# A change to a kernel

A Trainium2 kernel in raw Bass. Each change is traced through the code before it is run; then its result is given, and at the end why.

## The inputs

From the reference program:

~~~python
D_MODEL = 1024
BATCH = 1
SEQ = 1024
DEPTH = 1
ATT_HEADS = 8
ATT_KV_HEADS = 2
ATT_HEAD_DIM = 64
ATT_WIDTH = ATT_HEADS * ATT_HEAD_DIM
WINDOW = 128
ATT_BLOCK = 128
N_BUCKETS = 32
MAX_DISTANCE = 128
ML_HEADS = 4
ML_DQK = 64
ML_DV = 128
ML_WIDTH = ML_HEADS * ML_DV
ML_CHUNK = 64
CONV_K = 4
D_MIX = ATT_WIDTH + ML_WIDTH
IN_SPLITS = [ATT_WIDTH, ATT_KV_HEADS * ATT_HEAD_DIM, ATT_KV_HEADS * ATT_HEAD_DIM,
             ML_HEADS * ML_DQK, ML_HEADS * ML_DQK, ML_WIDTH, ML_WIDTH, ML_HEADS, ML_HEADS]
N_IN = sum(IN_SPLITS)
SPLIT_POINTS = [int(v) for v in np.cumsum(IN_SPLITS)[:-1]]
N_GROUPS = 4
EXPERTS_PER_GROUP = 4
N_EXPERTS = N_GROUPS * EXPERTS_PER_GROUP
TOP_K = 2
D_FF_EXPERT = 512
EPS = 1e-6
kernel_name = "hymba_swa_mlstm_hier_moe"
_drawn_inputs = setup_inputs
def setup_inputs(seed: int = 0) -> dict:
    key = jax.random.key(seed)
    ks = jax.random.split(key, 20)
    f32 = jnp.float32
    nrm = lambda k, shape, s: jax.random.normal(k, shape, f32) * s
    gate_b = jnp.concatenate([
        nrm(ks[9], (DEPTH, ML_HEADS), 0.1),
        jnp.linspace(3.0, 6.0, ML_HEADS, dtype=f32)[None, :] + nrm(ks[10], (DEPTH, ML_HEADS), 0.1)], axis=-1)
    return {
        "x": nrm(ks[0], (BATCH, SEQ, D_MODEL), 1.0),
        "rel_bias": nrm(ks[1], (N_BUCKETS, ATT_HEADS), 0.5),
        "norm_mix_g": 1.0 + nrm(ks[2], (DEPTH, D_MODEL), 0.02),
        "w_in": nrm(ks[3], (DEPTH, D_MODEL, N_IN), D_MODEL ** -0.5),
        "q_norm_g": 1.0 + nrm(ks[4], (DEPTH, ATT_HEAD_DIM), 0.02),
        "k_norm_g": 1.0 + nrm(ks[5], (DEPTH, ATT_HEAD_DIM), 0.02),
        "attn_sink": nrm(ks[6], (DEPTH, ATT_HEADS), 0.5),
        "conv_w": nrm(ks[7], (DEPTH, CONV_K, 2 * ML_HEADS * ML_DQK), CONV_K ** -0.5),
        "conv_b": nrm(ks[8], (DEPTH, 2 * ML_HEADS * ML_DQK), 0.02),
        "gate_b": gate_b,
        "mlstm_norm_g": 1.0 + nrm(ks[11], (DEPTH, ML_WIDTH), 0.02),
        "w_out": nrm(ks[12], (DEPTH, D_MIX, D_MODEL), D_MIX ** -0.5),
        "norm_ffn_g": 1.0 + nrm(ks[13], (DEPTH, D_MODEL), 0.02),
        "w_router_group": nrm(ks[14], (DEPTH, D_MODEL, N_GROUPS), D_MODEL ** -0.5),
        "b_router_group": nrm(ks[15], (DEPTH, N_GROUPS), 0.01),
        "w_router_expert": nrm(ks[16], (DEPTH, D_MODEL, N_EXPERTS), D_MODEL ** -0.5),
        "b_router_expert": nrm(ks[17], (DEPTH, N_EXPERTS), 0.01),
        "w_gate": nrm(ks[18], (DEPTH, N_EXPERTS, D_MODEL, D_FF_EXPERT), D_MODEL ** -0.5),
        "w_up": nrm(jax.random.fold_in(ks[18], 1), (DEPTH, N_EXPERTS, D_MODEL, D_FF_EXPERT), D_MODEL ** -0.5),
        "w_down": nrm(ks[19], (DEPTH, N_EXPERTS, D_FF_EXPERT, D_MODEL), D_FF_EXPERT ** -0.5),
    }
def setup_inputs(seed=0):
    import zlib
    import numpy as np
    out = dict(_drawn_inputs(seed))
    spreads = {}
    factors = {'q_norm_g': 6.43,
     'k_norm_g': 6.996,
     'attn_sink': 64.0,
     'conv_b': 2.866,
     'mlstm_norm_g': 10.103,
     'b_router_group': 62.3,
     'b_router_expert': 14.593,
     'norm_ffn_g': 3.235}
    for name, (base, spread) in spreads.items():
        noise = np.random.default_rng([zlib.crc32(name.encode()), seed]).standard_normal(out[name].shape)
        drawn = base * np.exp(spread * noise) if base else spread * noise
        out[name] = __import__('jax').numpy.asarray(drawn.astype(out[name].dtype))
    for name, factor in factors.items():
        out[name] = (out[name] * factor).astype(out[name].dtype)
    return out
~~~

## The kernel

This version passes the check below. Parts that the changes do not touch are left out, as marked.

~~~python
import concourse.bass as bass
from concourse import mybir
from contextlib import ExitStack
def hymba_layer_program(nc, x, rel_bias, norm_mix_g, w_in, q_norm_g, k_norm_g, attn_sink, conv_w, conv_b,
                        gate_b, mlstm_norm_g, w_out, norm_ffn_g, w_router_group, b_router_group,
                        w_router_expert, b_router_expert, w_gate, w_up, w_down, bucket_onehot, out):
    F32 = mybir.dt.float32
    I32 = mybir.dt.int32
    U32 = mybir.dt.uint32
    F32R = mybir.dt.float32r
    ALU = mybir.AluOpType
    ACT = mybir.ActivationFunctionType
    AX = mybir.AxisListType.X
    P = 128
    S, D = x.shape[1], x.shape[2]
    TILES = S // P
    KC = D // P
# ... lines 18 to 20 left out
    AW = HEADS * HD
    KVW = KVH * HD
    MH = gate_b.shape[1] // 2
# ... lines 24 to 31 left out
    NG = w_router_group.shape[2]
    NE = w_router_expert.shape[2]
    EPG = NE // NG
    FF = w_gate.shape[3]
    FC = FF // P
    HALF = D // 2
    EPS = 1e-6
# ... lines 39 to 45 stand in the diff
    ctx = ExitStack()
    with ctx:
        def sb(name, shape, dt=F32):
            return ctx.enter_context(nc.sbuf_tensor(name, shape, dt))
        def pb(name):
            return ctx.enter_context(nc.psum_tensor(name, [P, 512], F32))
        def sems(names):
            return [ctx.enter_context(nc.semaphore(n)) for n in names.split()]
# ... lines 54 to 60 left out
        NRES = KVG + CH
        PIECES, PW = 3 * FC, 2 * FF
        OUTP = D // P
# ... lines 64 to 67 left out
        hnT = sb("hnT", [P, KC, P])
        h2T = hnT
        wres = sb("w_res", [P, KC * NRES])
        wi = wres[:, :].rearrange("p (k n) -> p k n", k=KC)
        overlaid = ExitStack()
        def sb1(name, shape):
            return overlaid.enter_context(nc.sbuf_tensor(name, shape, F32))
# ... lines 75 to 89 left out
        ident = sb("ident", [P, P])
# ... lines 91 to 109 left out
        warm = sb("warm", [1, 2])
# ... lines 111 to 140 left out
        darg = sb("darg", [P, MH, P])
# ... lines 142 to 157 left out
        desti = sb("desti", [P, TILES, 2], I32)
        xg = hn
        yb = lg[:, :, :].rearrange("p a b -> p (a b)")
        NI = MAXT + 2
# ... lines 162 to 167 stand in the diff
        slot = [*pieces_of(wres, 6), slot_b[:, 0:PW], junk, gffn[:, :], xin[:, 0, :], xin[:, 1, :], h2[:, :]]
        slot_in = [*pieces_of(bias[:, :, :].rearrange("p h k -> p (h k)"), 2), h2[:, :], junk] * 2 + [h2[:, :], junk] * 2
        slot_out = [*pieces_of(wres, 6), gmix[:, :], wres[:, 0:PW]]
        EARLY = TILES - 3
        ints = sb("ints", [P, TCOLS + TILES], I32)
        route_e = sb("route_e", [P, TILES * (NG + 1)])
        iota_f, iota_m = sb("iota_f", [P, TCOLS]), sb("iota_m", [P, NG])
        off_e = sb("off_e", [P, TILES + 1, NE])
        Mall = sqk[:, 0:TILES * NE]
        onesm = kvg[:, 0:P]
        strict = darg[:, 0, :]
        mh = q_sb
        slot_1h = [hn[:, i * P:(i + 1) * P] for i in range(6)]
# ... lines 181 to 187 stand in the diff
                                 "ld_bias st_brow st_h st_ffn st_table st_zero")
        LDX = [ld_x0, ld_x1]
        (pool_const, pe_brow, dve_brow, pe_bias, dve_bias) = sems("pool_const pe_brow dve_brow pe_bias dve_bias")
        (pe_qkT, pe_hnT, pe_s0, pe_s1, pe_kvg, pe_g, pe_pT0, pe_pT1, pe_q, pe_pv0, pe_o, pe_cin, pe_st,
         pe_vm, pe_h, pe_u, pe_om, pe_mixT, pe_y0, pe_y1, pe_h2T, pe_r) = sems(
            "pe_qkT pe_hnT pe_s0 pe_s1 pe_kvg pe_g pe_pT0 pe_pT1 pe_q pe_pv0 pe_o pe_cin pe_st "
            "pe_vm pe_h pe_u pe_om pe_mixT pe_y0 pe_y1 pe_h2T pe_r")
        (act_v, act_qT, act_ssx, act_ln, act_hnT, act_p0, act_g, act_kvg, act_pT0, act_D, act_p1, act_q,
         act_pT1, act_cin, act_vm, act_mixT, act_qk, act_om, act_ssh, act_h2T, act_ssn) = sems(
            "act_v act_qT act_ssx act_ln act_hnT act_p0 act_g act_kvg act_pT0 act_D act_p1 act_q "
            "act_pT1 act_cin act_vm act_mixT act_qk act_om act_ssh act_h2T act_ssn")
        (dve_kg, dve_az, dve_hn, dve_nm0, dve_L0, dve_L1, dve_nm1, dve_ca, dve_hnT, dve_gT, dve_darg, dve_qg,
         dve_pT0, dve_pT1, dve_kw, dve_att, dve_sd, dve_qkn, dve_C, dve_mix, dve_mixT, dve_h,
         dve_h0, dve_hn2, dve_h2T, dve_rl, dve_cy, dve_sqk, dve_hss) = sems(
            "dve_kg dve_az dve_hn dve_nm0 dve_L0 dve_L1 dve_nm1 dve_ca dve_hnT dve_gT dve_darg dve_qg "
            "dve_pT0 dve_pT1 dve_kw dve_att dve_sd dve_qkn dve_C dve_mix dve_mixT dve_h "
            "dve_h0 dve_hn2 dve_h2T dve_rl dve_cy dve_sqk dve_hss")
        (pool_wr, pe_rp, act_rp) = sems("pool_router_pad pe_router_parts act_router_parts")
        (pool_rx, pool_rqk, pool_rhm, pool_rh, dve_const, dve_den) = sems("pool_rx pool_rqk pool_rhm pool_rh dve_const dve_den")
# ... lines 207 to 213 stand in the diff
         dve_mh, dve_mx, dve_hT, dve_y, pool_rowg, dve_wt) = sems(
            "ld_rows ld_gathered st_y act_hi lo_ready_w pe_mx pe_gateup pe_hT pe_down act_silu act_mx act_hT act_y "
            "dve_mh dve_mx dve_hT dve_y pool_rowg dve_wt")
        block = ctx.enter_context(nc.Block())
# ... lines 218 to 222 left out
        def wait(eng, sem, value):
            if not (isinstance(value, int) and value <= 0):
                eng.wait_ge(sem, value)
        class Chain:
            def __init__(self, eng, sem):
                self.eng, self.sem, self.base, self.n, self.start = eng, sem, 0, 0, 0
# ... lines 229 to 231 left out
            def at(self, base):
                self.base, self.n = self.start + base, 0
            def __call__(self, ins):
                self.n += 1
                ins.then_inc(self.sem, 1)
                self.wait(self.sem, self.base + self.n)
        def tiles(eng, body, chain=None, per_tile=0):
            base = 0
            def one(t, u, main, nxt, ahead, at):
# ... lines 241 to 256 left out
        def tiles2(eng, body, chain=None, per_tile=0):
            if chain is not None:
                chain.begin_tiles()
            def one(t, u, first, last):
# ... lines 261 to 276 left out
        def _(sp):
# ... lines 278 to 360 left out
            def load_piece(e, i):
                ei = slice(e, e + 1) if isinstance(e, int) else bass.ds(e, 1)
                dst = slot[i]
                if i < 2 * FC:
                    j, w = i // 2, (wg, wu)[i % 2]
                    dst, src = dst.rearrange("p (k n) -> p k n", k=2), w[ei, :, 2 * j:2 * j + 2, :].rearrange(
# ... lines 367 to 369 left out
                sp.dma_start(dst, src).then_inc(ld_piece[i], 16)
# ... lines 371 to 398 left out
            sp.wait_ge(pe_h2T, TILES)
            sp.wait_ge(st_h2, 16 * TILES)
            load_piece(0, 11)
# ... lines 402 to 410 stand in the diff
            chain = Chain(pool, pool_chain)
            chain(pool.memset(ident[:, :], 0.0))
            chain(pool.affine_select(out=ident[:, :], in_=ident[:, :], compare_op=ALU.not_equal, fill=1.0,
# ... lines 414 to 438 left out
            pool.memset(rows[:, :, 1], 0.0).then_inc(pool_const, 1)
# ... lines 440 to 449 left out
            def pwait(sem, value):
                pool.wait_ge(sem, value)
# ... lines 452 to 458 left out
            def scatter_early():
                pool.wait_ge(st_tab, 16)
                pool.wait_ge(dve_pay, 1)
                for t in range(EARLY):
                    for c in range(2):
                        pool.indirect_dma_start(
                            out=table, out_offset=bass.IndirectOffsetOnAxis(
                                ap=desti[:, t, c:c + 1].bitcast(U32), axis=0),
                            in_=pay[:, t, c, :], in_offset=None).then_inc(st_rows, 16)
# ... lines 468 to 478 left out
            def body2(t, u, first, last):
# ... lines 480 to 482 left out
                    scatter_early()
            tiles2(pool, body2, chain, 1)
            def gather():
# ... lines 486 to 498 stand in the diff
            gather()
            pool.wait_ge(dve_rows, 2)
            pool.wait_ge(pe_mx, 1)
# ... lines 502 to 508 stand in the diff
                pwait(pe_mx, t + 2)
                gather()
                pwait(act_y, t + 1)
# ... lines 512 to 518 stand in the diff
                last = pool.value_load(tabi[0:1, LAST + e:LAST + e + 1] if isinstance(e, int) else
# ... lines 520 to 531 stand in the diff
        def _(act):
            chain = Chain(act, act_chain)
            def cp(dst, src):
                return act.activation(dst, src, ACT.Copy)
            def hn_high(t):
                act.wait_ge(act_hnT, t + 2)
                act.wait_ge(dve_hnT, t + 2)
                cp(mxh[:, :, :], hnT[:, :, :]).then_inc(act_hnh, 1)
            def in_high(i):
                act.wait_ge(ld_piece[i], 16)
                cp(whi[:, i * PW:(i + 1) * PW], slot_in[i]).then_inc(hi0, 1)
            def out_high(i):
                act.wait_ge(ld_piece[i], 32)
                act.wait_ge(pe_om, TILES)
                act.activation(whi[:, i * PW:(i + 1) * PW], slot_out[i], ACT.Copy,
                               scale=gml[:, i - AW // P:i - AW // P + 1] if i >= AW // P else 1.0).then_inc(hi0, 1)
            def mix_high(t, u):
                act.wait_ge(pe_mixT, t + 1)
                for b in range(2):
                    cp(MX[u][0][:, 4 * b:4 * b + 4, :].rearrange("p a b -> p (a b)"), TB[b][:, :]).then_inc(act_mixT, 1)
# ... lines 552 to 562 left out
            def body(t, u, main, nxt, ahead):
                v = 1 - u
                if nxt:
                    act.wait_ge(pe_hnT, t + 2)
                    wait(act, pe_om, t + 1)
                    cp(hnT[:, 0:4, :].rearrange("p a b -> p (a b)"), T0[:, :]).then_inc(act_hnT, 1)
# ... lines 569 to 655 left out
                if nxt:
                    act.wait_ge(pe_om, t + 2)
                    wait(act, dve_mix, t + 1)
                    act.activation(osg, J0[:, :], ACT.Sigmoid).then_inc(act_om, 1)
            tiles(act, body, chain, 1)
            def h2T_half(t):
                act.wait_ge(pe_h2T, t + 1)
                cp(h2T[:, 0:4, :].rearrange("p a b -> p (a b)"), S0[:, :]).then_inc(act_h2T, 1)
            def router_parts(t):
                act.wait_ge(pe_rp, t + 1)
                cp(rpart[:, :], X0[:, 0:P]).then_inc(act_rp, 1)
            def body2(t, u, first, last):
# ... lines 668 to 673 left out
                if not first and not last:
# ... lines 675 to 677 left out
                if last:
                    router_parts(t - 1)
            tiles2(act, body2)
# ... lines 681 to 710 stand in the diff
            for i in range(4):
                split_hi(0, i, None)
            h2T_half(TILES - 1)
            split_hi(0, 4, None)
            router_parts(TILES - 1)
            for i in range(5, 2 * FC):
                split_hi(0, i, None)
            route_exp(TILES - EARLY, 2)
            for i in range(2 * FC, PIECES):
# ... lines 720 to 725 stand in the diff
                split(0, 2)
                hidden_hi(t, 0)
                split(2, 3)
                silu(t, 1)
                split(3, 5)
# ... lines 731 to 738 stand in the diff
                last = act.value_load(tabi[0:1, LAST + e:LAST + e + 1] if isinstance(e, int) else
# ... lines 740 to 746 stand in the diff
                def split(a, b):
                    for i in range(a, b):
                        split_hi(e + 1, i, last)
                tile(last, split)
            tile(inner_tiles(NE - 1), lambda a, b: None)
        @block.tensor
        def _(pe):
            def transposes(src, dst):
# ... lines 755 to 758 left out
                ins.then_inc(dst, 1)
# ... lines 760 to 763 left out
            def project(bank, group, done, main):
                w_h, w_l = (w[:, group * FC * PW:(group + 1) * FC * PW].rearrange("p (k n) -> p k n", k=KC)
                            for w in (whi, wlo))
                for k in range(KC):
                    if not main and k % 2 == 0:
                        pe.wait_ge(lo0, group * FC + k // 2 + 1)
# ... lines 770 to 772 left out
            pe.matmul(X0[0:HEADS, 0:P], rbt[:, 0:HEADS], rbt[:, HEADS:], start=True, stop=True).then_inc(pe_brow, 1)
# ... lines 774 to 778 left out
            def project_out(t, u, half):
# ... lines 780 to 786 left out
                cols = slice(half * HALF, (half + 1) * HALF)
# ... lines 788 to 965 left out
            def late_slots():
                pe.wait_ge(dve_h, TILES)
                n = len(slot_1h)
                for i in range(n):
                    pe.wait_ge(dve_onehot, i + 1)
                    ins = pe.matmul(J1[:, 0:2 * TCOLS], slot_1h[i], col_1h[i], start=(i == 0), stop=(i == n - 1))
                ins.then_inc(pe_late, 1)
# ... lines 973 to 992 left out
            tiles2(pe, body2)
            h2_T(TILES - 1)
            router(TILES - 1)
# ... lines 996 to 1002 stand in the diff
            dn_hi, lo_b = (w[:, 2 * FC * PW:].rearrange("p (c n) -> p c n", c=FC)
                            for w in (whi, wlo))
# ... lines 1005 to 1010 stand in the diff
                if half == 0:
                    wait(pe, dve_hT, 2 * t)
                for c in range(2):
                    ins = pe.transpose((S0, X0)[half][:, c * P:(c + 1) * P],
                                       mh[:, half * HF + c * P:half * HF + (c + 1) * P], ident[:, :])
                ins.then_inc(pe_hT, 1)
            def tile(t, e):
                pe.wait_ge(dve_mx, 2 * t + 2)
                wait(pe, dve_mh, 2 * t)
                for half, bank in enumerate((J0, J1)):
                    cols = slice(half * HF, (half + 1) * HF)
                    for k in range(KC):
                        if half == 0 and k % 2 == 0:
                            for i in (k, k + 1):
                                pe.wait_ge(*lo_ready(e, i))
                        ins = three(bank[:, :], mxh[:, k, :], mxl[:, k, :], gu_hi[:, :, k, cols], lo_a[:, :, k, cols],
                                    k == 0, k == KC - 1)
                        if half == 1 and k % 2 == 1:
                            ins.then_inc(pe_gup, 1)
                        if half == 1 and k == KC - 3:
                            hidden_T(t, 0)
                    if half == 0:
                        ins.then_inc(pe_gup, 1)
                rows_T(t + 1)
                wait(pe, act_y, t)
                wait(pe, dve_y, t)
                for c in range(FC):
                    if c == 1:
                        hidden_T(t, 1)
                    if c % 2 == 0:
                        pe.wait_ge(dve_hT, 2 * t + c // 2 + 1)
                    pe.wait_ge(*lo_ready(e, 2 * FC + c))
                    for half, b in enumerate((S1, O0)):
                        cols = slice(half * HALF, (half + 1) * HALF)
# ... lines 1045 to 1056 stand in the diff
        def _(dve):
            chain = Chain(dve, dve_chain)
            dve.wait_ge(pool_const, 6)
            dve.wait_ge(pe_brow, 1)
            dve.tensor_copy(brow[:, P:2 * P], X0[0:HEADS, 0:P]).then_inc(dve_brow, 1)
            dve.wait_ge(ld_gn, 16)
            chain(dve.tensor_scalar(gmix[:, :], gmix[:, :], float(D) ** 0.5, None, ALU.mult))
# ... lines 1064 to 1071 left out
            new = Space([vm[:, :, :].rearrange("p a b -> p (a b)"), qk[:, :, :].rearrange("p a b -> p (a b)"),
                         hnT[:, :, :].rearrange("p a b -> p (a b)")])
            def tt(out_, a, b, op):
                chain(dve.tensor_tensor(out_, a, b, op))
            def route_constants():
                ids, late_ids = new(TILES), new(TILES - EARLY)
                chain(dve.tensor_copy(iota_f[:, :], ints[:, 0:TCOLS]))
                chain(dve.tensor_scalar(iota_m[:, :], iota_f[:, 0:NG], -1.0e4, None, ALU.add))
                chain(dve.tensor_scalar(strict, tri[:, :], -0.5, None, ALU.is_gt))
                dve.tensor_tensor(strict, strict, ident[:, :], ALU.subtract)
                dve.memset(onesm, 1.0)
                dve.memset(off_e[:, :], 0.0)
                chain(dve.tensor_copy(ids, ints[:, TCOLS:]))
# ... lines 1085 to 1091 stand in the diff
                def bc(self, v, w):
                    return v.unsqueeze(2).to_broadcast([P, self.T, w])
                def first_max(self, vals, w):
                    T_ = self.T
                    mx, idx = new(T_), new(T_)
                    chain(dve.tensor_reduce(mx, vals, AX, ALU.max))
                    oh = new(T_ * w).rearrange("p (t n) -> p t n", n=w)
# ... lines 1099 to 1104 left out
                def groups(self):
                    a, b, T_ = self.a, self.b, self.T
# ... lines 1107 to 1118 left out
                def masks(self):
                    T_ = self.T
                    oh2, m2 = self.first_max(self.e2, EPG)
                    dve.tensor_tensor(route_e[:, T_ * NG:T_ * (NG + 1)], m2, self.m1, ALU.subtract).then_inc(dve_exps, 1)
# ... lines 1123 to 1129 left out
                def weights(self):
                    a, b, T_ = self.a, self.b, self.T
# ... lines 1132 to 1139 left out
                def slots(self):
                    a, b, T_ = self.a, self.b, self.T
# ... lines 1142 to 1162 left out
                def onehots(self, late_ids):
                    T_ = self.T
# ... lines 1165 to 1168 left out
                    for t in range(T_):
                        for c in range(2):
                            i = 2 * t + c
                            col = self.col[:, t, c:c + 1]
# ... lines 1173 to 1187 left out
            def in_low(i):
                dve.wait_ge(hi0, i + 1)
                at = slice(i * PW, (i + 1) * PW)
                dve.tensor_tensor(wlo[:, at], slot_in[i], whi[:, at].bitcast(F32), ALU.subtract).then_inc(lo0, 1)
            def out_low(i):
                dve.wait_ge(hi0, PIECES + i + 1)
                at = slice(i * PW, (i + 1) * PW)
# ... lines 1195 to 1370 left out
            def h2T_half(t):
                dve.wait_ge(pe_h2T, t + 1)
                dve.tensor_copy(h2T[:, 4:8, :].rearrange("p a b -> p (a b)"), S1[:, :]).then_inc(dve_h2T, 1)
# ... lines 1374 to 1378 left out
            early, late = Route(0, EARLY, 1), Route(EARLY, TILES, 2)
            def body2(t, u, first, last):
# ... lines 1381 to 1384 left out
                dve.tensor_tensor(xin[:, u, 0:HALF], J0[:, :], xin[:, u, 0:HALF], ALU.add).then_inc(dve_h0, 1)
                if not first:
                    h2T_half(t - 1)
# ... lines 1388 to 1394 stand in the diff
                    early.weights()
                    early.slots()
                    early.payload()
                dve.wait_ge(pe_y1, t + 1)
                dve.tensor_tensor(xin[:, u, HALF:], J1[:, :], xin[:, u, HALF:], ALU.add).then_inc(dve_h, 1)
# ... lines 1400 to 1410 left out
            def split_lo(e, i):
                dve.wait_ge(act_hi, e * PIECES + (i + 1))
                at = slice(order(i) * PW, order(i) * PW + PW)
                dve.tensor_tensor(wlo[:, at], slot[i], whi[:, at].bitcast(F32),
                                  ALU.subtract).then_inc(lo_ready(e, i)[0], 1)
# ... lines 1416 to 1421 left out
            for i in range(1, 3):
                split_lo(0, i)
            router_logits(TILES - 1)
            late.groups()
            late.masks()
# ... lines 1427 to 1467 stand in the diff
            def hidden(t, half):
                cols = slice(half * HF, (half + 1) * HF)
                dve.wait_ge(act_silu, 2 * t + half + 1)
                wait(dve, pe_hT, 2 * t)
                dve.tensor_tensor(mh[:, cols], sg[:, cols], (J0, J1)[half][:, HF:], ALU.mult).then_inc(dve_mh, 1)
            def rows_lo(t):
                for b in range(2):
                    dve.wait_ge(act_mx, 2 * t + b + 1)
                    at = slice(4 * b, 4 * b + 4)
                    dve.tensor_tensor(mxl[:, at, :].rearrange("p a b -> p (a b)"), TB[b][:, :],
                                      mxh[:, at, :].bitcast(F32).rearrange("p a b -> p (a b)"), ALU.subtract).then_inc(dve_mx, 1)
            def hidden_lo(t, half):
                dve.wait_ge(act_hT, 2 * t + half + 1)
                at = slice(2 * half, 2 * half + 2)
# ... lines 1482 to 1497 stand in the diff
                split(1, 2)
                hidden(t, 1)
                split(2, 3)
                hidden_lo(t, 1)
                rows_lo(t + 1)
                split(3, 2 * FC)
                weigh(t)
                split(2 * FC, PIECES)
            def inner_tiles(e):
                first = dve.value_load(tabi[0:1, FIRST + e:FIRST + e + 1] if isinstance(e, int) else
                                       tabi[0:1, bass.ds(e + FIRST, 1)], min_val=0, max_val=MAXT - 1)
                last = dve.value_load(tabi[0:1, LAST + e:LAST + e + 1] if isinstance(e, int) else
# ... lines 1510 to 1520 stand in the diff
            dve.wait_ge(dve_tab, 1)
            dve.wait_ge(dve_cols, 1)
            with dve.Fori(0, NE - 1) as e:
                last = inner_tiles(e)
                def split(a, b):
                    for i in range(a, b):
                        split_lo(e + 1, i)
# ... lines 1528 to 1561 left out
~~~

## The check

Each version is built for the chip and then run in the instruction-level simulator with its race detector on. The run must end, and the outputs must be finite and agree with the reference within bounds. A version can fail by a data race, a semaphore race, a deadlock, NaN or inf, wrong values, a read of memory that it has not written, or a refusal by the build. The simulator fills memory that was never written with NaN and refuses most reads of bytes that still belong to an earlier tile.

## Change 1, to the kernel above

~~~diff
--- before.py
+++ after.py
@@ -39,7 +39,9 @@
     NEG = -1.0e30
     NBK = rel_bias.shape[0]
     RLEN = 3 * P
-    MAXT = 2 * S // P + NE
+    HP = P // 2
+    HT = S // HP
+    MAXT = NE + (2 * S - 2 * P) // HP
     TCOLS = NE * S // P + 2
     OUTR = S + P
     x2 = x.rearrange("b s d -> (b s) d")
@@ -162,6 +164,13 @@
         FIRST, LAST, ROWS = 0, NE, 2 * NE
         tabi = sb("tabi", [1, 2 * NE + NI], I32)
         rows = sb("rows", [P, TCOLS, 2])
+        lists = hnT[:, :, :].rearrange("p a b -> p (a b)")[:, KC * P - 4 * TCOLS:].rearrange("p (a c) -> p a c", c=2)
+        whole, lower, upper = (lists[:, 0:NE * HT, :].rearrange("p (n c) w -> p n c w", c=2),
+                               *(lists[q * HP:(q + 1) * HP, 0:NE * HT, :].rearrange("p (e c h) w -> p e c h w", e=NE, h=2)
+                                 for q in range(2)))
+        order_t = sb("tile_order", [P, 1])
+        raw_rows = sb("rows_raw", [P, KC, HP])
+        raw_hidden = darg[:, 1:3, :]
         row_g, row_s = sb("row_g", [P, 1], I32), sb("row_s", [P, 1], I32)
         wt_t = sb("wt_t", [P, 2], F32)
         pieces_of = lambda b, n: [b[:, i * PW:(i + 1) * PW] for i in range(n)]
@@ -181,7 +190,9 @@
         col_1h = [*(lg[:, :, :].rearrange("p a b -> p (a b)")[:, i * 2 * TCOLS:(i + 1) * 2 * TCOLS] for i in range(3)),
                   *(cin[:, :, :].rearrange("p a b -> p (a b)")[:, i * 2 * TCOLS:(i + 1) * 2 * TCOLS] for i in range(2)),
                   q_sb[:, 0:2 * TCOLS]]
-        T0, T1, J0, J1, S0, S1, O0, X0 = [pb(f"bank_{n}") for n in "t0 t1 j0 j1 s0 s1 o0 x0".split()]
+        bank_t = ctx.enter_context(nc.psum_tensor("bank_t", [P, 2 * 512], F32))
+        T0, T1 = (bank_t[:, b * 512:(b + 1) * 512] for b in range(2))
+        J0, J1, S0, S1, O0, X0 = [pb(f"bank_{n}") for n in "j0 j1 s0 s1 o0 x0".split()]
         TB = [T0, T1]
         (ld_xn, ld_x0, ld_x1, ld_gn, ld_gf, ld_mix, st_mix, ld_w0, ld_w2, ld_wr, ld_c, ld_rb, ld_bias, st_brow, st_h, st_h2,
          st_tab, st_zero) = sems("ld_xnorm ld_x0 ld_x1 ld_gain ld_gain_ffn ld_mix st_mix ld_wkvg ld_wconv ld_wrouter ld_consts ld_relbias "
@@ -207,7 +218,8 @@
         (dve_chain, act_chain, pool_chain) = sems("dve_chain act_chain pool_chain")
         (dve_M, pe_pos, dve_pay, st_rows, dve_tab, dve_exps, act_exps) = sems(
             "dve_masks pe_positions dve_payload st_rows dve_tables dve_exponents act_exponentials")
-        (dve_onehot, pe_late, dve_rows, dve_cols) = sems("dve_onehots pe_late_slots dve_rows dve_columns")
+        (dve_onehot, pe_late, dve_rows, dve_cols, dve_lists, act_raw, sp_split) = sems(
+            "dve_onehots pe_late_slots dve_rows dve_columns dve_lists act_raw_rows sp_split_seen")
         (hi0, lo0, act_hnh, dve_hnl) = sems("hi_proj lo_proj act_hn_high dve_hn_low")
         ld_piece = sems(" ".join(f"ld_piece{j}" for j in range(PIECES)))
         (ld_rows, ld_g, st_y, act_hi, lo_ready_w, pe_mx, pe_gup, pe_hT, pe_dnp, act_silu, act_mx, act_hT, act_y,
@@ -402,9 +414,16 @@
             sp.wait_ge(st_rows, 16 * 2 * EARLY)
             sp.dma_start(rows[:, :, :], table_v).then_inc(ld_rows, 16)
             sp.wait_ge(pe_mx, 1)
+            sp.wait_ge(dve_tab, 1)
             with sp.Fori(1, NE) as e:
+                full = sp.value_load(tabi[0:1, bass.ds(e + (LAST - 1), 1)], min_val=0, max_val=MAXT - 1)
                 for i in range(PIECES):
                     sp.wait_ge(*lo_ready(e - 1, i))
+                    sp.sem_inc(sp_split, 1)
+                    if i < 2 * FC:
+                        sp.wait_ge(pe_gup, full * (FC + 1) + i // 2 + 1)
+                    else:
+                        sp.wait_ge(pe_dnp, full * FC + i - 2 * FC + 1)
                     load_piece(e, i)
         @block.gpsimd
         def _(pool):
@@ -486,13 +505,13 @@
                 pool.indirect_dma_start(
                     out=xg[:, :], out_offset=None, in_=ffn_in,
                     in_offset=bass.IndirectOffsetOnAxis(ap=row_g[:, 0:1].bitcast(U32), axis=0)).then_inc(ld_g, 16)
-            def scatter_add():
+            def scatter_add(n):
                 pool.indirect_dma_start(
-                    out=out, out_offset=bass.IndirectOffsetOnAxis(ap=row_s[:, 0:1].bitcast(U32), axis=0),
-                    in_=yb[:, :], in_offset=None, compute_op=ALU.add).then_inc(st_y, 16)
+                    out=out, out_offset=bass.IndirectOffsetOnAxis(ap=row_s[0:n, 0:1].bitcast(U32), axis=0),
+                    in_=yb[0:n, :], in_offset=None, compute_op=ALU.add).then_inc(st_y, 16)
             def pick(dst, t):
-                col = pool.value_load(tabi[0:1, bass.ds(t + ROWS, 1)], min_val=0, max_val=TCOLS - 1)
-                pool.tensor_copy(dst[:, :], rows[:, bass.ds(col, 1), 0:1].rearrange(
+                col = pool.value_load(tabi[0:1, bass.ds(t + ROWS, 1)], min_val=0, max_val=2 * TCOLS - 2)
+                pool.tensor_copy(dst[:, :], lists[:, bass.ds(col, 1), 0:1].rearrange(
                     "p a c -> p (a c)")).then_inc(pool_rowg, 1)
             pool.wait_ge(st_h2, 16 * TILES)
             pool.wait_ge(dve_rows, 1)
@@ -502,7 +521,8 @@
             gather()
             pool.wait_ge(st_h, 16 * TILES)
             pool.wait_ge(dve_tab, 1)
-            def tile(t):
+            pool.wait_ge(dve_lists, 4)
+            def tile(t, n):
                 pwait(ld_g, 16 * t + 32)
                 pick(row_g, t + 2)
                 pwait(pool_rowg, 2 * t + 1)
@@ -512,7 +532,7 @@
                 pwait(dve_y, t + 1)
                 pick(row_s, t)
                 pwait(pool_rowg, 2 * t + 2)
-                scatter_add()
+                scatter_add(n)
             def inner_tiles(e):
                 first = pool.value_load(tabi[0:1, FIRST + e:FIRST + e + 1] if isinstance(e, int) else
                                         tabi[0:1, bass.ds(e + FIRST, 1)], min_val=0, max_val=MAXT - 1)
@@ -520,12 +540,12 @@
                                        tabi[0:1, bass.ds(e + LAST, 1)], min_val=0, max_val=MAXT - 1)
                 with pool.If(first < last):
                     with pool.Fori(first, last) as t:
-                        tile(t)
+                        tile(t, HP)
                 return last
             with pool.Fori(0, NE - 1) as e:
-                tile(inner_tiles(e))
+                tile(inner_tiles(e), P)
             end = inner_tiles(NE - 1)
-            tile(end)
+            tile(end, P)
             pwait(st_y, 16 * end + 16)
             pwait(ld_g, 16 * end + 48)
         @block.scalar
@@ -681,30 +701,38 @@
             sg = cy[:, :, :].rearrange("p a b -> p (a b)")
             HF = FF // 2
             def silu(t, half):
-                act.wait_ge(pe_gup, (FC + 1) * t + (1 if half == 0 else FC + 1))
+                act.wait_ge(pe_gup, (FC + 1) * (t + 1) + (1 if half == 0 else FC + 1))
                 wait(act, dve_mh, 2 * t)
                 act.activation(sg[:, half * HF:(half + 1) * HF], (J0, J1)[half][:, 0:HF], ACT.Silu).then_inc(act_silu, 1)
             def rows_hi(t):
                 act.wait_ge(pe_mx, t + 1)
                 if not (isinstance(t, int) and t == 0):
-                    act.wait_ge(pe_gup, (FC + 1) * t)
+                    act.wait_ge(pe_gup, (FC + 1) * (t + 1))
                 for b in range(2):
                     cp(mxh[:, 4 * b:4 * b + 4, :].rearrange("p a b -> p (a b)"), TB[b][:, :]).then_inc(act_mx, 1)
+            def rows_raw(t):
+                act.wait_ge(dve_mx, 2 * t + 2)
+                cp(raw_rows[:, :, :], bank_t[:, :].rearrange("p (k n) -> p k n", k=KC)[:, :, 0:HP]).then_inc(act_raw, 1)
             def hidden_hi(t, half):
                 act.wait_ge(pe_hT, 2 * t + half + 1)
-                wait(act, pe_dnp, FC * t)
+                wait(act, pe_dnp, FC * (t + 1))
                 cp(mhh[:, 2 * half:2 * half + 2, :].rearrange("p a b -> p (a b)"),
                    (S0, X0)[half][:, 0:HF]).then_inc(act_hT, 1)
             def weigh(t):
-                act.wait_ge(pe_dnp, FC * (t + 1))
+                act.wait_ge(pe_dnp, FC * (t + 2))
                 act.wait_ge(dve_wt, t + 1)
                 act.wait_ge(st_y, 16 * t)
                 act.activation(yb[:, 0:HALF], S1[:, :], ACT.Copy, scale=wt_t[:, 0:1]).then_inc(act_y, 1)
+            def weigh_half(t):
+                act.wait_ge(pe_dnp, FC * (t + 2))
+                act.wait_ge(dve_wt, t + 1)
+                act.wait_ge(st_y, 16 * t)
+                act.activation(yb[0:HP, HALF:], S1[HP:, :], ACT.Copy, scale=wt_t[HP:, 0:1]).then_inc(act_y, 1)
             def split_hi(e, i, last):
                 act.wait_ge(ld_piece[i], e * 16 + (48 if i < OUTP else 32))
                 if last is not None:
                     sem, n = split_free(i)
-                    act.wait_ge(sem, last * (FC + 1) + n + 1 if i < 2 * FC else last * FC + n)
+                    act.wait_ge(sem, last * (FC + 1) + n + FC + 2 if i < 2 * FC else last * FC + n + FC)
                 at = order(i) * PW
                 cp(whi[:, at:at + PW], slot[i]).then_inc(act_hi, 1)
             act.wait_ge(pe_y1, TILES)
@@ -720,6 +748,7 @@
                 split_hi(0, i, None)
             act.wait_ge(dve_tab, 1)
             rows_hi(0)
+            rows_raw(0)
             def tile(t, split):
                 act.activation(warm[:, 0:1], warm[:, 1:2], ACT.Silu)
                 silu(t, 0)
@@ -731,8 +760,21 @@
                 hidden_hi(t, 1)
                 rows_hi(t + 1)
                 split(5, 2 * FC)
+                rows_raw(t + 1)
                 weigh(t)
                 split(2 * FC, PIECES)
+            def half_tile(t):
+                act.activation(warm[:, 0:1], warm[:, 1:2], ACT.Silu)
+                act.wait_ge(pe_gup, (FC + 1) * (t + 2))
+                wait(act, dve_mh, 2 * t)
+                act.activation(sg[:, 0:HF], J0[:, 0:HF], ACT.Silu).then_inc(act_silu, 2)
+                act.wait_ge(pe_hT, 2 * t + 2)
+                wait(act, pe_dnp, FC * (t + 1))
+                cp(raw_hidden.rearrange("p a b -> p (a b)"), S0[:, 0:HF])\
+                    .then_inc(act_hT, 2)
+                rows_hi(t + 1)
+                rows_raw(t + 1)
+                weigh_half(t)
             def inner_tiles(e):
                 first = act.value_load(tabi[0:1, FIRST + e:FIRST + e + 1] if isinstance(e, int) else
                                        tabi[0:1, bass.ds(e + FIRST, 1)], min_val=0, max_val=MAXT - 1)
@@ -740,7 +782,7 @@
                                       tabi[0:1, bass.ds(e + LAST, 1)], min_val=0, max_val=MAXT - 1)
                 with act.If(first < last):
                     with act.Fori(first, last) as t:
-                        tile(t, lambda a, b: None)
+                        half_tile(t)
                 return last
             with act.Fori(0, NE - 1) as e:
                 last = inner_tiles(e)
@@ -996,7 +1038,6 @@
             router_sum(TILES - 1)
             positions(TILES - EARLY, 2)
             late_slots()
-            pe.wait_ge(dve_tab, 1)
             HF = FF // 2
             gu_hi, lo_a = (w[:, 0:2 * FC * PW].rearrange("p (g k n) -> p g k n", g=2, k=KC)
                             for w in (whi, wlo))
@@ -1005,6 +1046,7 @@
             def rows_T(t):
                 pe.wait_ge(ld_g, 16 * (t + 1))
                 wait(pe, dve_mx, 2 * t)
+                wait(pe, act_raw, t)
                 transposes(xg, pe_mx)
             def hidden_T(t, half):
                 pe.wait_ge(dve_mh, 2 * t + half + 1)
@@ -1045,12 +1087,58 @@
                         ins = three(b[:, :], mhh[:, c, :], mhl[:, c, :], dn_hi[:, c, cols], lo_b[:, c, cols],
                                     c == 0, c == FC - 1)
                     ins.then_inc(pe_dnp, 1)
+            raw_gu = [[slot[2 * j + i].rearrange("p (k n) -> p k n", k=2) for i in range(2)] for j in range(FC)]
+            raw_both = [wres[:, 2 * j * PW:2 * (j + 1) * PW].rearrange("p (g k n) -> p g k n", g=2, k=2) for j in range(3)]
+            def half_tile(t, e):
+                pe.wait_ge(act_raw, t + 1)
+                wait(pe, dve_mh, 2 * t)
+                for k in range(KC):
+                    j, kk = k // 2, k % 2
+                    if kk == 0:
+                        for i in (k, k + 1):
+                            pe.wait_ge(ld_piece[i], e * 16 + (48 if i < OUTP else 32))
+                    for side in range(2):
+                        cols, out_ = slice(side * HF, (side + 1) * HF), J0[side * HP:(side + 1) * HP, :]
+                        if j < 3:
+                            ins = pe.matmul(out_, raw_rows[:, k, :], raw_both[j][:, :, kk, cols], start=(k == 0), stop=False,
+                                            skip_group_check=True)
+                    if j == 3:
+                        for g in range(2):
+                            for side in range(2):
+                                ins = pe.matmul(J0[side * HP:(side + 1) * HP, g * HF:(g + 1) * HF], raw_rows[:, k, :],
+                                                raw_gu[j][g][:, kk, side * HF:(side + 1) * HF], start=False,
+                                                stop=(k == KC - 1), skip_group_check=True)
+                    if kk == 1:
+                        ins.then_inc(pe_gup, 1 if j < 3 else 2)
+                rows_T(t + 1)
+                wait(pe, act_y, t)
+                wait(pe, dve_y, t)
+                pe.wait_ge(dve_mh, 2 * t + 2)
+                for c in range(2):
+                    ins = pe.transpose(S0[:, c * P:(c + 1) * P], mh[:, c * P:(c + 1) * P], ident[:, :])
+                ins.then_inc(pe_hT, 2)
+                pe.wait_ge(act_hT, 2 * t + 2)
+                for c in range(FC):
+                    pe.wait_ge(ld_piece[2 * FC + c], e * 16 + 32)
+                    for side in range(2):
+                        ins = pe.matmul(S1[side * HP:(side + 1) * HP, :], raw_hidden[:, c % 2, c // 2 * HP:(c // 2 + 1) * HP],
+                                        slot[2 * FC + c][:, side * HALF:(side + 1) * HALF], start=(c == 0), stop=(c == FC - 1))
+                    ins.then_inc(pe_dnp, 1)
             def expert(e):
                 first = pe.value_load(tabi[0:1, bass.ds(e + FIRST, 1)], min_val=0, max_val=MAXT - 1)
                 last = pe.value_load(tabi[0:1, bass.ds(e + LAST, 1)], min_val=0, max_val=MAXT - 1)
-                with pe.Fori(first, last + 1) as t:
-                    tile(t, e)
+                with pe.If(first < last):
+                    with pe.Fori(first, last) as t:
+                        half_tile(t, e)
+                tile(last, e)
+            def tile_order():
+                pe.wait_ge(dve_lists, 1)
+                pe.transpose(X0[0:1, 0:P], order_t[:, :], ident[:, :]).then_inc(pe_late, 1)
+            tile_order()
+            pe.sem_inc(pe_gup, FC + 1)
+            pe.sem_inc(pe_dnp, FC)
             rows_T(0)
+            pe.wait_ge(dve_tab, 1)
             with pe.Fori(0, NE) as e:
                 expert(e)
         @block.vector
@@ -1085,7 +1173,7 @@
                 for c in range(2):
                     dve.tensor_copy(pay[:, :, c, 0], ids)
                 chain(dve.tensor_scalar(late_ids, ids[:, EARLY:], -float(S), None, ALU.add))
-                return late_ids
+                return late_ids, ids
             class Route:
                 def __init__(self, a, b, n):
                     self.a, self.b, self.n, self.T = a, b, n, b - a
@@ -1388,7 +1476,7 @@
                 if not last:
                     mix_low(t + 1, 1 - u)
                 if prep:
-                    late.ids = route_constants()
+                    late.ids, late.tiles = route_constants()
                 if mid:
                     early.groups()
                 if last:
@@ -1427,41 +1515,60 @@
             late.weights()
             late.slots()
             late.onehots(late.ids)
+            cnt = off_e[:, TILES, :]
+            NH = HT - 2
+            thr, more = new(NH), new(NE * NH).rearrange("p (e k) -> p e k", e=NE)
+            te, cum = new(NE), new(NE)
+            chain(dve.tensor_scalar(thr, iota_f[:, 0:NH], float(HP), float(P), ALU.mult, ALU.add))
+            tt(more, cnt.unsqueeze(2).to_broadcast([P, NE, NH]), thr.unsqueeze(1).to_broadcast([P, NE, NH]), ALU.is_gt)
+            chain(dve.tensor_reduce(te, more, AX, ALU.add))
+            chain(dve.tensor_scalar(te, te, 1.0, None, ALU.add))
             dve.wait_ge(ld_rows, 16)
             dve.wait_ge(pe_late, 1)
+            dve.wait_ge(pe_h2T, TILES)
             chain(dve.tensor_tensor(rows[:, :, :], rows[:, :, :], J1[:, 0:2 * TCOLS].rearrange("p (c a) -> p a c", c=2),
                                     ALU.add))
-            dve.tensor_copy(row_g[:, :], rows[:, 0, 0:1]).then_inc(dve_rows, 1)
+            extra = new(1)
+            tt(extra, rows[:, 1, 0:1], rows[:, 0, 0:1], ALU.subtract)
+            dve.scalar_tensor_tensor(row_g[:, :], extra, more[:, 0, 0:1], rows[:, 0, 0:1], ALU.mult, ALU.add)\
+                .then_inc(dve_rows, 1)
+            ones_e = new(NE)
+            chain(dve.memset(ones_e, 1.0))
+            chain(dve.tensor_tensor_scan(cum, ones_e, te, 0.0, ALU.mult, ALU.add))
             one = slice(0, 1)
-            T_ = TILES
-            cnt = off_e[one, T_, :]
-            cmp = new(NE * (T_ - 1))[one, :].rearrange("p (e k) -> p e k", e=NE)
-            thr = new(T_ - 1)[one, :]
-            chain(dve.tensor_scalar(thr, iota_f[one, 1:T_], float(P), None, ALU.mult))
-            tt(cmp, cnt.unsqueeze(2).to_broadcast([1, NE, T_ - 1]), thr.unsqueeze(1).to_broadcast([1, NE, T_ - 1]),
-               ALU.is_gt)
-            te, cum = new(NE)[one, :], new(NE)[one, :]
-            chain(dve.tensor_reduce(te, cmp, AX, ALU.add))
-            chain(dve.tensor_scalar(te, te, 1.0, None, ALU.add))
-            on = new(NE)[one, :]
-            chain(dve.memset(on, 1.0))
-            chain(dve.tensor_tensor_scan(cum, on, te, 0.0, ALU.mult, ALU.add))
-            chain(dve.tensor_tensor(tabi[:, FIRST:FIRST + NE], cum, te, ALU.subtract))
-            dve.tensor_scalar(tabi[:, LAST:LAST + NE], cum, -1.0, None, ALU.add).then_inc(dve_tab, 1)
+            chain(dve.tensor_tensor(tabi[:, FIRST:FIRST + NE], cum[one, :], te[one, :], ALU.subtract))
+            dve.tensor_scalar(tabi[:, LAST:LAST + NE], cum[one, :], -1.0, None, ALU.add).then_inc(dve_tab, 1)
+            def order_of_tiles():
+                t_ = late.tiles[:, 0:1]
+                past, past_rows, ends = new(NE), new(NE), new(NE)
+                n_past, n_rows, n_end, at = new(1), new(1), new(1), new(1)
+                chain(dve.tensor_scalar(past, cum, t_, None, ALU.is_le))
+                chain(dve.tensor_reduce(n_past, past, AX, ALU.add))
+                tt(past_rows, past, te, ALU.mult)
+                chain(dve.tensor_reduce(n_rows, past_rows, AX, ALU.add))
+                chain(dve.tensor_scalar(ends, cum, t_, 1.0, ALU.subtract, ALU.is_equal))
+                chain(dve.tensor_reduce(n_end, ends, AX, ALU.add))
+                tt(at, t_, n_rows, ALU.subtract)
+                chain(dve.tensor_scalar(at, at, 2.0, None, ALU.add))
+                chain(dve.scalar_tensor_tensor(n_end, n_end, at, at, ALU.mult, ALU.subtract))
+                chain(dve.scalar_tensor_tensor(at, n_past, float(HT), n_end, ALU.mult, ALU.subtract))
+                dve.tensor_scalar(order_t[:, :], at, float(2 * TCOLS - 2), None, ALU.min).then_inc(dve_lists, 1)
+            order_of_tiles()
+            def list_columns():
+                chain(dve.tensor_copy(lists[:, 0::2, :], rows[:, :, :]))
+                top = rows[0:HP, 0:NE * (HT // 2), :].rearrange("p (e c) w -> p e c w", e=NE)
+                low = rows[HP:, 0:NE * (HT // 2), :].rearrange("p (e c) w -> p e c w", e=NE)
+                dve.tensor_copy(upper[:, :, 1:, 0, :], top[:, :, 1:, :]).then_inc(dve_lists, 1)
+                dve.tensor_copy(upper[:, :, :, 1, :], low).then_inc(dve_lists, 1)
+                dve.tensor_copy(lower[:, :, :, 1, :], low).then_inc(dve_lists, 1)
             def columns():
-                big = new(NI * NE)[one, :].rearrange("p (t e) -> p t e", e=NE)
-                skip, col = new(NE)[one, :], new(NI)[one, :]
-                chain(dve.tensor_scalar(skip, te, -1.0, float(S // P), ALU.mult, ALU.add))
-                tt(big, cum.unsqueeze(1).to_broadcast([1, NI, NE]),
-                   iota_f[one, 0:NI].unsqueeze(2).to_broadcast([1, NI, NE]), ALU.is_le)
-                tt(big, big, skip.unsqueeze(1).to_broadcast([1, NI, NE]), ALU.mult)
-                chain(dve.tensor_reduce(col, big, AX, ALU.add))
-                tt(col, col, iota_f[one, 0:NI], ALU.add)
-                dve.tensor_scalar(tabi[:, ROWS:ROWS + NI], col, float(TCOLS - 1), None, ALU.min).then_inc(dve_cols, 1)
+                dve.wait_ge(pe_late, 2)
+                dve.tensor_copy(tabi[:, ROWS:ROWS + NI], X0[0:1, 0:NI]).then_inc(dve_cols, 1)
                 dve.wait_ge(dve_cols, 1)
+                dve.wait_ge(dve_lists, 4)
                 dve.wait_ge(ld_g, 16)
-                at = dve.value_load(tabi[0:1, ROWS + 1:ROWS + 2], min_val=0, max_val=TCOLS - 1)
-                dve.tensor_copy(row_g[:, :], rows[:, bass.ds(at, 1), 0:1].rearrange("p a c -> p (a c)"))\
+                at = dve.value_load(tabi[0:1, ROWS + 1:ROWS + 2], min_val=0, max_val=2 * TCOLS - 2)
+                dve.tensor_copy(row_g[:, :], lists[:, bass.ds(at, 1), 0:1].rearrange("p a c -> p (a c)"))\
                     .then_inc(dve_rows, 1)
             sg = cy[:, :, :].rearrange("p a b -> p (a b)")
             HF = FF // 2
@@ -1482,16 +1589,32 @@
                 dve.tensor_tensor(mhl[:, at, :].rearrange("p a b -> p (a b)"), (S0, X0)[half][:, 0:HF],
                                   mhh[:, at, :].bitcast(F32).rearrange("p a b -> p (a b)"), ALU.subtract).then_inc(dve_hT, 1)
             def weigh(t):
-                dve.wait_ge(pe_dnp, FC * (t + 1))
+                dve.wait_ge(pe_dnp, FC * (t + 2))
                 dve.wait_ge(dve_wt, t + 1)
                 dve.wait_ge(st_y, 16 * t)
                 dve.tensor_scalar(yb[:, HALF:], O0[:, :], wt_t[:, 0:1], None, ALU.mult).then_inc(dve_y, 1)
+            def pick_weights(t):
+                col = dve.value_load(tabi[0:1, bass.ds(t + ROWS, 1)], min_val=0, max_val=2 * TCOLS - 2)
+                dve.tensor_copy(wt_t[:, 0:1], lists[:, bass.ds(col, 1), 1:2].rearrange("p a c -> p (a c)"))\
+                    .then_inc(dve_wt, 1)
+            def half_tile(t):
+                wait(dve, act_y, t)
+                wait(dve, dve_y, t)
+                pick_weights(t)
+                dve.wait_ge(act_silu, 2 * t + 2)
+                wait(dve, pe_hT, 2 * t)
+                dve.tensor_tensor(mh[:, 0:HF], sg[:, 0:HF], J0[:, HF:], ALU.mult).then_inc(dve_mh, 2)
+                dve.wait_ge(act_hT, 2 * t + 2)
+                dve.sem_inc(dve_hT, 2)
+                rows_lo(t + 1)
+                dve.wait_ge(pe_dnp, FC * (t + 2))
+                dve.wait_ge(dve_wt, t + 1)
+                dve.wait_ge(st_y, 16 * t)
+                dve.tensor_scalar(yb[0:HP, 0:HALF], S1[0:HP, :], wt_t[0:HP, 0:1], None, ALU.mult).then_inc(dve_y, 1)
             def tile(t, split):
                 wait(dve, act_y, t)
                 wait(dve, dve_y, t)
-                col = dve.value_load(tabi[0:1, bass.ds(t + ROWS, 1)], min_val=0, max_val=TCOLS - 1)
-                dve.tensor_copy(wt_t[:, 0:1], rows[:, bass.ds(col, 1), 1:2].rearrange("p a c -> p (a c)")
-                                .bitcast(F32)).then_inc(dve_wt, 1)
+                pick_weights(t)
                 hidden(t, 0)
                 split(0, 1)
                 hidden_lo(t, 0)
@@ -1510,11 +1633,14 @@
                                       tabi[0:1, bass.ds(e + LAST, 1)], min_val=0, max_val=MAXT - 1)
                 with dve.If(first < last):
                     with dve.Fori(first, last) as t:
-                        tile(t, lambda a, b: None)
+                        half_tile(t)
                 return last
-            for i in range(3, 2 * FC):
+            for i in range(3, 6):
                 split_lo(0, i)
             rows_lo(0)
+            for i in range(6, 2 * FC):
+                split_lo(0, i)
+            list_columns()
             columns()
             for i in range(2 * FC, PIECES):
                 split_lo(0, i)
~~~

### Trace

1. The diff, hunk by hunk.
- `MAXT` becomes 16 + (2048 − 256)/64 = 44, with `HP` = 64, `HT` = 16; `NI` = 46, `TCOLS` stays 130.
- `lists` aliases the last 520 words of `hnT` (columns 504 to 1023), shape [128, 260, 2]; views `whole`, `lower`, `upper`; new `order_t`, `raw_rows` [128, 8, 64]; `raw_hidden` = `darg[:, 1:3, :]`.
- `T0`, `T1` become halves of one two-bank tensor `bank_t`.
- New semaphores `dve_lists`, `act_raw`, `sp_split`.
- SP: loads `full`, increments `sp_split`, waits on `pe_gup` and `pe_dnp` before `load_piece`.
- Pool: `scatter_add(n)`, `pick` reads `lists`, inner tiles scatter 64 rows.
- ScalarE: `pe_gup`/`pe_dnp` waits shifted by one tile; `rows_raw`, `weigh_half`, `half_tile`.
- TensorE: `half_tile` with fp32 matmuls into partition halves of `J0`, `S1`; `tile_order`; pre-increments 5 and 4; `dve_tab` wait moved.
- VectorE: new tile counts, `order_of_tiles`, `list_columns`, `pick_weights`, `half_tile`.

2. Counts per tile. PE `half_tile` adds 1 + 1 + 1 + 2 = 5 to `pe_gup`, 4 to `pe_dnp`, 2 to `pe_hT`. `act_silu`, `act_hT`, `dve_mh`, `dve_hT` each gain 2, as in a full tile. After tile t, `pe_gup` = 5(t + 2) and `pe_dnp` = 4(t + 2): for t = 0, 10 and 8. `silu(0, 1)` waits 5 + 5 = 10, `weigh(0)` waits 8, `rows_hi(1)` waits 10. `split_hi` gains exactly FC + 1 and FC over the old values. The shifted waits agree.

3. SP waits. With `full` = last tile of expert e − 1, the value `full * 5 + i // 2 + 1` is at most `full * 5 + 4`, while `pe_gup` = 5(`full` + 1) once tile `full` − 1, the last half tile and last raw reader of `slot`, is done. For `full` = 3, i = 0: wait 16; pre-increment 5 plus tiles 0, 1 give 15, tile 2's first pair gives 16, issued after k = 1, which reads pieces 0 and 1. For i = 6: wait 19 would be passed by the jump 18 to 20. The simulator may see an overshoot here, but one instruction alone meets the wait. `pe_dnp`: `3 * 4 + c + 1` follows piece 8 + c of tile 2. For `full` = 0 the pre-increments satisfy it. Slots are not reloaded early.

4. Pre-increments. `pe.sem_inc(pe_gup, FC + 1)` is a sequencer update, carrying no completion of matmuls that PE has not waited for. Waits the pre-increments alone meet: on ScalarE `hidden_hi(0, ·)`, or `half_tile`'s own wait when tile 0 is a half tile, at `pe_dnp` 4, where formerly the value waited for was 0, and step 3's. Later engine increments are issued behind it on PE. No data rests on it.

5. Cycle at start-up? PE `tile_order` needs `dve_lists` 1, given by `order_of_tiles` before any dependence on `pe_mx`. `rows_T(0)` needs `ld_g` 16, from the gather after `dve_rows` 1. VectorE `rows_lo(0)` needs `act_mx` 2, from `rows_hi(0)` after `dve_tab`, already set. `rows_raw(0)` waits `dve_mx` 2. `columns()` waits `pe_late` 2. In a half tile, ScalarE `rows_raw(t + 1)` waits `dve_mx` 2t + 4, which VectorE gives after `act_hT` 2t + 2 and `act_mx`, both earlier on ScalarE. The chain is acyclic.

6. PSUM. `rows_raw` reads both banks of `bank_t` after `dve_mx`, and `wait(pe, act_raw, t)` keeps the next transposes off. `raw_rows` is rewritten after `pe_gup` 5(t + 2) in `rows_hi(t + 1)`. In `S1`, VectorE reads partitions 0 to 63 and ScalarE 64 to 127; the Trainium skill, "PSUM — Partial Sum Buffer", states that different quadrants of one bank may be accessed together, and that a first matmul clears bits only on quadrants it writes, so the two `start=(k == 0)` groups in `J0` are independent. `S0` is last read in a full tile by `hidden_lo(t, 0)`, ahead of `dve_y`, which PE awaits. `X0[0:1]` stays unwritten until `columns()` copies it, since the first `hidden_T(·, 1)` needs `dve_mh`, produced later on VectorE. No conflict shows.

7. Do all bytes of `lists` get written? Even columns 0 to 258 come from the first copy; odd columns below 256 from `lower` and `upper` with h = 1. Columns 257 and 259 are not filled by `list_columns`; the clamp is 258, even. Tile order: `n_end` becomes `n_end·at − at`; `at` = 16·`n_past` − that, so the last tile takes column 16e and half tile j takes 16e + j + 2. For 300 rows: thresholds 128, 192, 256 give `te` = 4; columns 2, 3, 4 cover rows 128 to 319, column 0 rows 0 to 127. `upper` receives the same tokens, so `wt_t[HP:]` matches. The first `row_g` picks `rows[:, 1]` when `more[:, 0, 0]` is set, whose first 64 partitions equal column 2. The indexing holds.

8. Writes over `hnT`. `lists` overlays `h2T`, written by ScalarE `h2T_half(7)` (columns 0 to 511) and read by `router(7)`. VectorE has passed `router_logits(7)` and `pe_late` 1, which follow the router on PE. The added wait on `pe_h2T` is already implied. `new` also draws on `hnT` as its third region; the allocator `Space` is left out, so whether `more` (224 words) and the rest reach column 504 cannot be settled. `list_columns` runs after the last use of these temporaries, apart from same-engine ordering long since chained.

9. Same-engine neighbours. In `list_columns` the first copy is chained; the three others write disjoint bytes. `top` and `low` only read. `extra` is chained before `row_g`; `order_of_tiles` reads `cum` after a chained scan; `order_t` reads a chained `at`. `pick_weights` in the first tile follows `dve_lists` 4 and `dve_cols` 1. Dynamic reads of `lists` by Pool follow `pool.wait_ge(dve_lists, 4)`. The tile body waits `ld_g` 32, which follows `dve_rows` 2 and so `dve_cols`.

10. Legality. Copies between partitions 0 and 64 have one input of 64 partitions; `weigh_half` has input and scale both at 64, output at 0 in SBUF. Matmul outputs start at partitions 0 and 64 with 64 stationary columns, at most 512 wide. `tensor_scalar` and the scans have inputs from partition 0. `tabi` writes are int32 in SBUF. `raw_hidden` avoids `strict` at `darg[:, 0]`; the last ScalarE write is ordered before PE by `act_hT`, and rewritten after `pe_dnp` 4(t + 1). SBUF grows by about 2.1 KiB; the total cannot be formed from the printed lines.

11. Removed waits. PE's `dve_tab` wait returns before `Fori`. SP's `value_load` of `tabi[LAST…]` follows its new `dve_tab` wait. Half tiles leave `yb[64:]` unread by `scatter_add(HP)`, and the stale upper rows of `mh` are not used. Every gathered index is a valid row id.

12. Weighing. No certain fault follows from the printed lines. Open risks, in the order met: SBUF space at build, the unseen `Space` overlap with `lists`, and how sequencer increments are judged. The riskiest new access is PE's raw read of `slot` against SP's reload, closed by `sp.wait_ge(pe_gup, full * (FC + 1) + i // 2 + 1)` and its `pe_dnp` twin. A pass is forecast, with moderate confidence.

Verdict before the run: it passes the check (chance of passing: 57 in 100).

### Result

The version passed the check. It also gave the right result on a Trainium2 chip.

## Why change 1 passed

A near version failed with a data race:

~~~text
PsumBankConflict: PSUM bank conflict (core 0): DVE READ(bank_t) and the earlier Activation READ(bank_t) both use PSUM bank 0, partitions 0-31, and nothing orders them: the earlier instruction is Activation instruction #405 and engine DVE is only synchronized with Activation instructions through #403.
Prior Instruction I-1559 : ACT Activation out=[dt.float32@rows_raw_set:[[512, 128], [1, 512]]] in=[dt.float32@bank_t_set:[[1024, 128], [128, 8], [1, 64]], 0, 1, 0] func=ActivationFunctionType.Copy  update:S[act_raw_rows]++1
[cut]
~~~

From that version to this one (the hunks that bear on the fault; 6 others are left out):

~~~diff
--- before.py
+++ after.py
@@ -710,4 +712,5 @@
                     cp(mxh[:, 4 * b:4 * b + 4, :].rearrange("p a b -> p (a b)"), TB[b][:, :]).then_inc(act_mx, 1)
             def rows_raw(t):
+                act.wait_ge(dve_mx, 2 * t + 2)
                 cp(raw_rows[:, :, :], bank_t[:, :].rearrange("p (k n) -> p k n", k=KC)[:, :, 0:HP]).then_inc(act_raw, 1)
             def hidden_hi(t, half):
~~~

The most exposed new access is `rows_raw`, a second ScalarE read of `bank_t`, whose two banks VectorE's `rows_lo` also reads. In the expert phase of the original kernel ScalarE read `TB[b]` only in `rows_hi`, and `dve.wait_ge(act_mx, 2 * t + b + 1)` put VectorE behind it. `rows_raw` comes after that increment, so that wait does not cover it. The line `act.wait_ge(dve_mx, 2 * t + 2)` does: `rows_lo(t)` adds 1 per bank, so 2t + 2 means both VectorE reads have completed. `wait(pe, act_raw, t)` then holds off the next transposes.

The near version lacks that line. Its message names the copy into `rows_raw` (I-1559, Activation #405) against a DVE read of `bank_t`, bank 0, partitions 0-31, with DVE synchronized only through #403. The DVE instruction is cut from the message; it is likely `rows_lo`'s subtract on `TB[0]`.

The rule comes from the message and from the Trainium skill, "PSUM — Partial Sum Buffer": two engines on one bank and quadrant at once collide, read against read included, and the readers mostly get wrong data. No chip result is shown for the near version. This version gave the right result on a chip.

The trace in hindsight. Step 6 decided it: "`rows_raw` reads both banks of `bank_t` after `dve_mx`", though it did not name VectorE's read as the hazard, and step 12 ranked SP's reload higher. Step 3's counts hold: tile 2's first pair gives 16, and the wait for 19 (i = 6, 7) is met by the jump from 18 to 20. Step 6's "`S0` is last read in a full tile by `hidden_lo(t, 0)`, ahead of `dve_y`" holds. Step 11 is false where it says "the stale upper rows of `mh` are not used". In a half tile VectorE writes `mh[:, 0:HF]` on all 128 partitions, the upper 64 holding the second half of the hidden columns for the same tokens; PE transposes them, and the down matmuls for c = 2, 3 read them through `raw_hidden`. The stale, unused part is `mh[:, HF:]`. Steps 8 and 10 rested on left-out lines (`Space`, the SBUF total). The pass settles space, the `lists` overlap for these inputs, and the checker's acceptance of the sequencer increments.

To carry over. When a change adds a second read of a PSUM bank on one engine, check that it is ordered against the other engine's reads of that bank and quadrant: a wait on the first read's semaphore does not cover it, and read against read collides.
